# S5 mixer start-up: order of the first tile's lag products and input copies on TensorE and ScalarE

A Trainium2 kernel in raw Bass, reviewed for correctness before it was run.

## The reference

~~~python
import math
import jax, jax.numpy as jnp
from jax import lax
import numpy as np
D_MODEL = 1024
BATCH = 1
SEQ = 512
DEPTH = 2
N_MIXERS = 2
SSM_GROUP = 16
SSM_GROUPS = D_MODEL // SSM_GROUP
SSM_STATE = 64
CONV_WIDTH = 3
FFN_HIDDEN = ((8 * D_MODEL + 3 * 256 - 1) // (3 * 256)) * 256
N_SSM_LAYERS = (DEPTH + 1) // 2
N_CONV_LAYERS = DEPTH // 2
RMS_EPS = 1e-6
DT_MIN = 1e-3
DT_MAX = 1e-1
def rms_norm(x, g):
    x32 = x.astype(jnp.float32)
    y = x32 * lax.rsqrt(jnp.mean(x32 * x32, axis=-1, keepdims=True) + RMS_EPS)
    return (y * g.astype(jnp.float32)).astype(x.dtype)
def modulate(h, shift, scale):
    return h * (1.0 + scale) + shift
def _ssm_combine(e1, e2):
    a1r, a1i, b1r, b1i = e1
    a2r, a2i, b2r, b2i = e2
    ar = a2r * a1r - a2i * a1i
    ai = a2r * a1i + a2i * a1r
    br = a2r * b1r - a2i * b1i + b2r
    bi = a2r * b1i + a2i * b1r + b2i
    return (ar, ai, br, bi)
def s5_mixer(h, a_re, a_im, log_step, b_re, b_im, c_re, c_im, d, w_out):
    bsz, seqlen, _ = h.shape
    f32 = jnp.float32
    u = h.astype(f32).reshape(bsz, seqlen, SSM_GROUPS, SSM_GROUP)
    lr = jnp.minimum(a_re.astype(f32), -1e-4)
    li = a_im.astype(f32)
    dt = jnp.exp(log_step.astype(f32))[:, None]
    mag = jnp.exp(lr * dt)
    abr = mag * jnp.cos(li * dt)
    abi = mag * jnp.sin(li * dt)
    den = lr * lr + li * li
    qr = ((abr - 1.0) * lr + abi * li) / den
    qi = (abi * lr - (abr - 1.0) * li) / den
    br, bim = b_re.astype(f32), b_im.astype(f32)
    bbar_re = qr[..., None] * br - qi[..., None] * bim
    bbar_im = qr[..., None] * bim + qi[..., None] * br
    bu_re = jnp.einsum('blgh,gph->blgp', u, bbar_re)
    bu_im = jnp.einsum('blgh,gph->blgp', u, bbar_im)
    a_r = jnp.broadcast_to(abr[None, None], (1, seqlen, SSM_GROUPS, SSM_STATE))
    a_i = jnp.broadcast_to(abi[None, None], (1, seqlen, SSM_GROUPS, SSM_STATE))
    _, _, xr, xi = lax.associative_scan(_ssm_combine, (a_r, a_i, bu_re, bu_im), axis=1)
    y = (jnp.einsum('ghp,blgp->blgh', c_re.astype(f32), xr)
         - jnp.einsum('ghp,blgp->blgh', c_im.astype(f32), xi))
    y = y.reshape(bsz, seqlen, D_MODEL) + d.astype(f32) * h.astype(f32)
    y = jax.nn.gelu(y).astype(h.dtype)
    val, gate = jnp.split(y @ w_out, 2, axis=-1)
    return val * jax.nn.sigmoid(gate)
def short_conv_mixer(h, w_in, conv_w, w_out):
    bg, cg, v = jnp.split(h @ w_in, 3, axis=-1)
    cv = cg * v
    conv = lax.conv_general_dilated(
        cv, conv_w[:, None, :].astype(cv.dtype), window_strides=(1,),
        padding=[(CONV_WIDTH - 1, 0)], dimension_numbers=('NWC', 'WIO', 'NWC'),
        feature_group_count=D_MODEL)
    return (bg * conv) @ w_out
def swiglu(h, w_in, w_out):
    g, u = jnp.split(h @ w_in, 2, axis=-1)
    return (jax.nn.silu(g) * u) @ w_out
def first_inputs(seed: int = 0) -> dict:
    key = jax.random.key(seed)
    ks = jax.random.split(key, 24)
    D, G, P, H, F = D_MODEL, SSM_GROUPS, SSM_STATE, SSM_GROUP, FFN_HIDDEN
    nrm = jax.random.normal
    x = nrm(ks[0], (BATCH, SEQ, D), jnp.float32)
    c = nrm(ks[1], (BATCH, D), jnp.float32)
    norm1_g = 1.0 + 0.02 * nrm(ks[2], (DEPTH, D), jnp.float32)
    norm2_g = 1.0 + 0.02 * nrm(ks[3], (DEPTH, D), jnp.float32)
    w_ada = 0.5 * D ** -0.5 * nrm(ks[4], (DEPTH, D, 6 * D), jnp.float32)
    b_ada = 0.01 * nrm(ks[5], (DEPTH, 6 * D), jnp.float32)
    n_idx = jnp.arange(P, dtype=jnp.float32)
    ssm_a_re = -0.5 + 0.01 * nrm(ks[6], (N_SSM_LAYERS, G, P), jnp.float32)
    ssm_a_im = math.pi * n_idx + 0.01 * nrm(ks[7], (N_SSM_LAYERS, G, P), jnp.float32)
    ssm_log_step = jax.random.uniform(ks[8], (N_SSM_LAYERS, G), jnp.float32,
                                      math.log(DT_MIN), math.log(DT_MAX))
    ssm_b_re = (2 * H) ** -0.5 * nrm(ks[9], (N_SSM_LAYERS, G, P, H), jnp.float32)
    ssm_b_im = (2 * H) ** -0.5 * nrm(ks[10], (N_SSM_LAYERS, G, P, H), jnp.float32)
    ssm_c_re = (2 * P) ** -0.5 * nrm(ks[11], (N_SSM_LAYERS, G, H, P), jnp.float32)
    ssm_c_im = (2 * P) ** -0.5 * nrm(ks[12], (N_SSM_LAYERS, G, H, P), jnp.float32)
    ssm_d = nrm(ks[13], (N_SSM_LAYERS, D), jnp.float32)
    ssm_w_out = D ** -0.5 * nrm(ks[14], (N_SSM_LAYERS, D, 2 * D), jnp.float32)
    conv_w_in = D ** -0.5 * nrm(ks[15], (N_CONV_LAYERS, D, 3 * D), jnp.float32)
    conv_w = CONV_WIDTH ** -0.5 * nrm(ks[16], (N_CONV_LAYERS, CONV_WIDTH, D), jnp.float32)
    conv_w_out = D ** -0.5 * nrm(ks[17], (N_CONV_LAYERS, D, D), jnp.float32)
    w_ffn_in = D ** -0.5 * nrm(ks[18], (DEPTH, D, 2 * F), jnp.float32)
    w_ffn_out = F ** -0.5 * nrm(ks[19], (DEPTH, F, D), jnp.float32)
    final_g = 1.0 + 0.02 * nrm(ks[20], (D,), jnp.float32)
    return {"x": x, "c": c, "norm1_g": norm1_g, "norm2_g": norm2_g,
            "w_ada": w_ada, "b_ada": b_ada,
            "ssm_a_re": ssm_a_re, "ssm_a_im": ssm_a_im, "ssm_log_step": ssm_log_step,
            "ssm_b_re": ssm_b_re, "ssm_b_im": ssm_b_im,
            "ssm_c_re": ssm_c_re, "ssm_c_im": ssm_c_im,
            "ssm_d": ssm_d, "ssm_w_out": ssm_w_out,
            "conv_w_in": conv_w_in, "conv_w": conv_w, "conv_w_out": conv_w_out,
            "w_ffn_in": w_ffn_in, "w_ffn_out": w_ffn_out, "final_g": final_g}
def first_block(x, c, norm1_g, norm2_g, w_ada, b_ada,
              ssm_a_re, ssm_a_im, ssm_log_step, ssm_b_re, ssm_b_im,
              ssm_c_re, ssm_c_im, ssm_d, ssm_w_out,
              conv_w_in, conv_w, conv_w_out,
              w_ffn_in, w_ffn_out, final_g):
    c_act = jax.nn.silu(c)
    for i in range(DEPTH):
        mods = c_act @ w_ada[i] + b_ada[i]
        sh1, sc1, g1, sh2, sc2, g2 = [m[:, None, :] for m in jnp.split(mods, 6, axis=-1)]
        h = modulate(rms_norm(x, norm1_g[i]), sh1, sc1)
        j = i // N_MIXERS
        if i % N_MIXERS == 0:
            mix = s5_mixer(h, ssm_a_re[j], ssm_a_im[j], ssm_log_step[j],
                           ssm_b_re[j], ssm_b_im[j], ssm_c_re[j], ssm_c_im[j],
                           ssm_d[j], ssm_w_out[j])
        else:
            mix = short_conv_mixer(h, conv_w_in[j], conv_w[j], conv_w_out[j])
        x = x + g1 * mix
        h = modulate(rms_norm(x, norm2_g[i]), sh2, sc2)
        x = x + g2 * swiglu(h, w_ffn_in[i], w_ffn_out[i])
    return rms_norm(x, final_g)
N_ATTN_LAYERS = (DEPTH + 1) // 2
N_HGRN_LAYERS = DEPTH // 2
ATTN_HEAD_DIM = 64
ATTN_HEADS = D_MODEL // ATTN_HEAD_DIM
DILATED_PATTERNS = ((128, 1), (512, 4), (2048, 16))
N_GROUPS = len(DILATED_PATTERNS)
ROPE_THETA = 10000.0
HGRN_EXPAND = 128
HGRN_HEADS = D_MODEL // HGRN_EXPAND
HGRN_DK = HGRN_EXPAND
HGRN_DV = D_MODEL // HGRN_HEADS
HGRN_CHUNK = 64
D_FF = 4 * D_MODEL
LN_EPS = 1e-5
DEEPNORM_ALPHA = (2 * DEPTH) ** 0.25
DEEPNORM_BETA = (8 * DEPTH) ** -0.25
F32 = jnp.float32
def layer_norm(x, g, b):
    xf = x.astype(F32)
    mu = jnp.mean(xf, axis=-1, keepdims=True)
    var = jnp.mean(jnp.square(xf - mu), axis=-1, keepdims=True)
    return ((xf - mu) * lax.rsqrt(var + LN_EPS) * g.astype(F32) + b.astype(F32)).astype(x.dtype)
def rotary(x, pos):
    e = x.shape[-1]
    half = e // 2
    inv = ROPE_THETA ** (-jnp.arange(half, dtype=F32) * (2.0 / e))
    ang = pos.astype(F32)[:, None] * inv[None, :]
    cos = jnp.cos(ang)[None, :, None, :]
    sin = jnp.sin(ang)[None, :, None, :]
    xf = x.astype(F32)
    x1, x2 = xf[..., :half], xf[..., half:]
    return jnp.concatenate([x1 * cos - x2 * sin, x2 * cos + x1 * sin], axis=-1).astype(x.dtype)
def dilated_window_attention(q, k, v, window, dilation):
    B, S, H, E = q.shape
    blk = window // dilation
    span = dilation * blk
    s_pad = -(-S // span) * span
    n = s_pad // dilation
    nb = n // blk
    pad = ((0, 0), (0, s_pad - S), (0, 0), (0, 0))
    def to_blocks(t):
        t = jnp.pad(t, pad).reshape(B, n, dilation, H, E).transpose(0, 2, 1, 3, 4)
        return t.reshape(B * dilation, nb, blk, H, E)
    def with_prev(t):
        prev = jnp.pad(t, ((0, 0), (1, 0), (0, 0), (0, 0), (0, 0)))[:, :-1]
        return jnp.concatenate([prev, t], axis=2)
    qb, kb, vb = to_blocks(q), to_blocks(k), to_blocks(v)
    kk, vv = with_prev(kb), with_prev(vb)
    s = jnp.einsum('znqhe,znkhe->znhqk', qb, kk).astype(F32) * (E ** -0.5)
    qi = jnp.arange(blk)[:, None]
    kj = jnp.arange(2 * blk)[None, :]
    dist = qi + blk - kj
    in_band = (dist >= 0) & (dist <= blk)
    kabs = jnp.arange(nb)[:, None, None] * blk + kj[None] - blk
    valid = in_band[None] & (kabs >= 0)
    s = jnp.where(valid[None, :, None], s, -jnp.inf)
    m = jnp.max(s, axis=-1, keepdims=True)
    p = jnp.exp(s - m)
    l = jnp.sum(p, axis=-1, keepdims=True)
    o = jnp.einsum('znhqk,znkhe->znqhe', (p / l).astype(v.dtype), vv)
    lse = (m + jnp.log(l))[..., 0].transpose(0, 1, 3, 2)
    def from_blocks(t):
        t = t.reshape(B, dilation, n, *t.shape[3:]).swapaxes(1, 2)
        return t.reshape(B, s_pad, *t.shape[3:])[:, :S]
    return from_blocks(o), from_blocks(lse)
def dilated_attention_mixer(x, w_in, w_out):
    B, S, _ = x.shape
    proj = (x @ w_in).reshape(B, S, N_GROUPS, 3, ATTN_HEADS, ATTN_HEAD_DIM)
    pos = jnp.arange(S)
    outs, lses = [], []
    for g, (window, dilation) in enumerate(DILATED_PATTERNS):
        q = rotary(proj[:, :, g, 0], pos)
        k = rotary(proj[:, :, g, 1], pos)
        o, lse = dilated_window_attention(q, k, proj[:, :, g, 2], window, dilation)
        outs.append(o)
        lses.append(lse)
    wts = jax.nn.softmax(jnp.stack(lses, axis=0), axis=0)
    o = jnp.einsum('gbsh,gbshe->bshe', wts, jnp.stack(outs, axis=0).astype(F32))
    return o.reshape(B, S, ATTN_HEADS * ATTN_HEAD_DIM).astype(x.dtype) @ w_out
def forget_lower_bounds(lb_logits):
    c = jnp.cumsum(jax.nn.softmax(lb_logits.astype(F32), axis=0), axis=0)
    return c - c[0]
def hgrn2_mixer(x, w_in, w_out, norm_g, lb):
    B, S, _ = x.shape
    H, K, V, C = HGRN_HEADS, HGRN_DK, HGRN_DV, HGRN_CHUNK
    nc = S // C
    q_raw, f_raw, i_raw = jnp.split(x @ w_in, [H * K, 2 * H * K], axis=-1)
    z = f_raw.astype(F32)
    log_f = jnp.logaddexp(jnp.log(lb), jnp.log1p(-lb) + jax.nn.log_sigmoid(z))
    key = (1.0 - lb) * jax.nn.sigmoid(-z)
    q = jax.nn.silu(q_raw.astype(F32))
    v = i_raw.astype(F32)
    def chunks(t, d):
        return t.reshape(B, nc, C, H, d).transpose(0, 3, 1, 2, 4)
    q, key, log_f, v = chunks(q, K), chunks(key, K), chunks(log_f, K), chunks(v, V)
    b = jnp.cumsum(log_f, axis=3)
    q_dec = q * jnp.exp(b)
    k_dec = key * jnp.exp(-b)
    causal = jnp.tril(jnp.ones((C, C), dtype=bool))
    a = jnp.where(causal, jnp.einsum('bhcid,bhcjd->bhcij', q_dec, k_dec), 0.0)
    o_intra = jnp.einsum('bhcij,bhcje->bhcie', a, v)
    b_last = b[:, :, :, -1:, :]
    kv = jnp.einsum('bhcjd,bhcje->bhcde', key * jnp.exp(b_last - b), v)
    chunk_decay = jnp.exp(b_last[:, :, :, 0, :])
    def step(state, inp):
        dec, kv_c = inp
        return dec[..., None] * state + kv_c, state
    s0 = jnp.zeros((B, H, K, V), F32)
    _, states = lax.scan(step, s0, (jnp.moveaxis(chunk_decay, 2, 0), jnp.moveaxis(kv, 2, 0)))
    o_inter = jnp.einsum('bhcid,cbhde->bhcie', q_dec, states)
    o = (o_intra + o_inter).transpose(0, 2, 3, 1, 4).reshape(B, S, H, V)
    o = o * lax.rsqrt(jnp.mean(o * o, axis=-1, keepdims=True) + RMS_EPS) * norm_g.astype(F32).reshape(H, V)
    return o.reshape(B, S, H * V).astype(x.dtype) @ w_out
def squared_relu_mlp(x, w_up, w_down):
    return jnp.square(jax.nn.relu(x @ w_up)) @ w_down
def second_inputs(seed: int = 0) -> dict:
    key = jax.random.key(seed)
    ks = jax.random.split(key, 13)
    d_attn_in = N_GROUPS * 3 * ATTN_HEADS * ATTN_HEAD_DIM
    d_attn_out = ATTN_HEADS * ATTN_HEAD_DIM
    d_hgrn_in = 2 * HGRN_HEADS * HGRN_DK + HGRN_HEADS * HGRN_DV
    d_hgrn_out = HGRN_HEADS * HGRN_DV
    nrm = lambda k, shape, scale: jax.random.normal(k, shape, F32) * scale
    return {
        'x': nrm(ks[0], (BATCH, SEQ, D_MODEL), 1.0),
        'attn_w_in': nrm(ks[1], (N_ATTN_LAYERS, D_MODEL, d_attn_in), D_MODEL ** -0.5),
        'attn_w_out': nrm(ks[2], (N_ATTN_LAYERS, d_attn_out, D_MODEL), d_attn_out ** -0.5 * DEEPNORM_BETA),
        'hgrn_w_in': nrm(ks[3], (N_HGRN_LAYERS, D_MODEL, d_hgrn_in), D_MODEL ** -0.5),
        'hgrn_w_out': nrm(ks[4], (N_HGRN_LAYERS, d_hgrn_out, D_MODEL), d_hgrn_out ** -0.5 * DEEPNORM_BETA),
        'hgrn_norm_g': 1.0 + nrm(ks[5], (N_HGRN_LAYERS, d_hgrn_out), 0.02),
        'lb_logits': nrm(ks[6], (DEPTH, HGRN_HEADS * HGRN_DK), 0.1),
        'ln_mix_g': 1.0 + nrm(ks[7], (DEPTH, D_MODEL), 0.02),
        'ln_mix_b': nrm(ks[8], (DEPTH, D_MODEL), 0.02),
        'ln_ffn_g': 1.0 + nrm(ks[9], (DEPTH, D_MODEL), 0.02),
        'ln_ffn_b': nrm(ks[10], (DEPTH, D_MODEL), 0.02),
        'ffn_w_up': nrm(ks[11], (DEPTH, D_MODEL, D_FF), D_MODEL ** -0.5),
        'ffn_w_down': nrm(ks[12], (DEPTH, D_FF, D_MODEL), D_FF ** -0.5 * DEEPNORM_BETA),
    }
def second_block(x, attn_w_in, attn_w_out, hgrn_w_in, hgrn_w_out, hgrn_norm_g, lb_logits,
              ln_mix_g, ln_mix_b, ln_ffn_g, ln_ffn_b, ffn_w_up, ffn_w_down):
    lbs = forget_lower_bounds(lb_logits)
    for i in range(DEPTH):
        j = i // N_MIXERS
        if i % N_MIXERS == 0:
            y = dilated_attention_mixer(x, attn_w_in[j], attn_w_out[j])
        else:
            y = hgrn2_mixer(x, hgrn_w_in[j], hgrn_w_out[j], hgrn_norm_g[j], lbs[i])
        x = layer_norm(DEEPNORM_ALPHA * x + y, ln_mix_g[i], ln_mix_b[i])
        y = squared_relu_mlp(x, ffn_w_up[i], ffn_w_down[i])
        x = layer_norm(DEEPNORM_ALPHA * x + y, ln_ffn_g[i], ln_ffn_b[i])
    return x
def setup_inputs(seed=0):
    out = dict(first_inputs(seed))
    for name, value in second_inputs(seed + 1).items():
        if name != "x":
            out[name + "_2"] = value
    return out
def reference(
    x, c, norm1_g, norm2_g, w_ada, b_ada, ssm_a_re, ssm_a_im, ssm_log_step, ssm_b_re, ssm_b_im,
    ssm_c_re, ssm_c_im, ssm_d, ssm_w_out, conv_w_in, conv_w, conv_w_out, w_ffn_in, w_ffn_out,
    final_g, attn_w_in_2, attn_w_out_2, hgrn_w_in_2, hgrn_w_out_2, hgrn_norm_g_2, lb_logits_2,
    ln_mix_g_2, ln_mix_b_2, ln_ffn_g_2, ln_ffn_b_2, ffn_w_up_2, ffn_w_down_2,
):
    x = first_block(
        x, c, norm1_g, norm2_g, w_ada, b_ada, ssm_a_re, ssm_a_im, ssm_log_step, ssm_b_re,
        ssm_b_im, ssm_c_re, ssm_c_im, ssm_d, ssm_w_out, conv_w_in, conv_w, conv_w_out, w_ffn_in,
        w_ffn_out, final_g,
    )
    return second_block(
        x, attn_w_in_2, attn_w_out_2, hgrn_w_in_2, hgrn_w_out_2, hgrn_norm_g_2, lb_logits_2,
        ln_mix_g_2, ln_mix_b_2, ln_ffn_g_2, ln_ffn_b_2, ffn_w_up_2, ffn_w_down_2,
    )
_drawn_inputs = setup_inputs
def setup_inputs(seed=0):
    import zlib
    import numpy as np
    out = dict(_drawn_inputs(seed))
    spreads = {}
    factors = {'norm1_g': 4.498,
     'norm2_g': 6.319,
     'b_ada': 2.91,
     'ssm_a_re': 64.0,
     'ssm_a_im': 47.384,
     'ssm_log_step': 55.64,
     'ssm_b_re': 64.0,
     'ssm_b_im': 64.0,
     'ssm_c_re': 64.0,
     'ssm_c_im': 64.0,
     'final_g': 2.819,
     'hgrn_norm_g_2': 24.077,
     'lb_logits_2': 8.0}
    for name, (base, spread) in spreads.items():
        noise = np.random.default_rng([zlib.crc32(name.encode()), seed]).standard_normal(out[name].shape)
        drawn = base * np.exp(spread * noise) if base else spread * noise
        out[name] = __import__('jax').numpy.asarray(drawn.astype(out[name].dtype))
    for name, factor in factors.items():
        out[name] = (out[name] * factor).astype(out[name].dtype)
    return out
~~~

## The kernel before

This version passed the check below.

Parts that the change does not touch are left out, as marked.

~~~python
import itertools
import math
from contextlib import ExitStack
import numpy as np
from concourse import mybir
from concourse.alu_op_type import AluOpType as ALU
F32 = mybir.dt.float32
F32R = mybir.dt.float32r
BF16 = mybir.dt.bfloat16
I32 = mybir.dt.int32
ACT = mybir.ActivationFunctionType
AX = mybir.AxisListType
P = 128
D = 1024
T = 512
KT = D // P
HALF = 4 * 512
FFN0 = 2816
FFN1 = 4096
DFF_CHUNKS0 = (8, 8, 6)
CL = 8
NC_S5 = T // CL
ALPHA = 4 ** 0.25
RMS_EPS, LN_EPS = 1e-6, 1e-5
N_ADA = 24
N_ADA_PE = 8
ADA2 = [8, 12, 13, 9, 14, 15, 10, 11, 16, 17, 18, 19] + list(range(20, 2 * N_ADA))
ADA2_END = (3, 7, 10, 12)
NEG = -1.0e30
KEY0 = (0, 0, 32, 64)
P_SSM = 0
P_FFN_A = P_SSM + 4
P_CONV = P_FFN_A + 17
P_CONVO = P_CONV + 8
P_FFN_B = P_CONVO + 2
P_ATTN = P_FFN_B + 17
P_ATTNO = P_ATTN + 24
P_FFN_C = P_ATTNO + 2
P_HGRN = P_FFN_C + 16
P_HGRNO = P_HGRN + 10
P_FFN_D = P_HGRNO + 2
N_PAIRS = P_FFN_D + 16
# ... lines 43 to 49 left out
HB = ((6, 0), (6, 0), (6, 4), (6, 4))
HO = ((6, 2), (6, 2), (6, 4), (6, 4))
HG_Q_ACC = (2, 0, 0, 0)
H2 = T // 2
LAST = {1: P_FFN_A - 1, 2: P_CONV - 1, 3: P_FFN_B - 1, 4: P_ATTN - 1, 5: P_FFN_C - 1, 6: P_HGRN - 1, 7: P_FFN_D - 1, 8: N_PAIRS - 1}
LN_INDEX = {5: 0, 6: 1, 7: 2, 8: 3}
# ... lines 56 to 85 left out
def build(nc, xT, xU, cT, cC, adap, adaw, bada, norms, s5a, s5bc, s5d, wstream, convw, lnp, hgn, lbl,
          rot, masks, hmask, consts, jsel, gsel, out):
    with ExitStack() as ctx:
        masks = masks.bitcast(BF16)
        def sem(name):
            return ctx.enter_context(nc.semaphore(name))
        def sb(name, shape, dt=F32, c=ctx):
            return c.enter_context(nc.sbuf_tensor(name, shape, dt))
        X = sb("X", [P, KT, T])
        cst = sb("cst", [P, 3 * P + 4])
        ident, ones_d, ones_h = cst[:, 0:P], cst[:, P:2 * P], cst[:, 2 * P:3 * P]
        MODS = sb("MODS", [P, 96])
        NRM = sb("NRM", [P, 5, KT])
        AM = sb("AM", [P, 4, KT])
        LNP = sb("LNP", [P, 8, KT])
        CW = sb("CW", [P, 3, KT])
        HG = sb("HG", [P, KT])
        LB = sb("LB", [P, 4, KT])
# ... lines 104 to 118 left out
        PS = ctx.enter_context(nc.psum_tensor("PS", [P, 8, 512], F32))
# ... lines 120 to 124 left out
        FG = sb("FG", [P, 2, 4, 8, 16], c=s5)
        Bb = sb("Bb", [P, 2, 2, 64], c=s5)
        pad = sb("pad", [P, 256], c=s5)
        AB_U = sb("AB_U", [P, 8, 16], c=s5)
        S5A = sb("S5A", [P, 3, 32], c=s5)
        prmi = sb("prmi", [P, 32], I32, c=s5)
        XU = sb("XU", [P, 64, NC_S5], c=s5)
        BC = sb("BC", [P, 4, 32, 16], c=s5)
        RHO = sb("RHO", [P, 32, NC_S5], c=s5)
# ... lines 134 to 137 left out
        PH = sb("PH", [P, 7, 32], c=s5)
        SH = sb("SH", [P, 7, 32], c=s5)
        ct = sb("ct", [P, 2 * T], c=s5)
        GS = sb("GS", [P, P + 8], c=s5)
# ... lines 142 to 145 left out
        CS = sb("CS", [P, 2, 32, NC_S5], c=s5)
        AP_ = sb("AP_", [P, 2, 9, 32], c=s5)
        QP = sb("QP", [P, 2, 8, 32], c=s5)
        nid = sb("nid", [P, P], F32R, c=s5)
        FT = sb("FT", [P, 2, 4, P], c=s5)
        KPX = sb("KPX", [48, 8 * 240], c=s5)
        KP = KPX[0:16, :].rearrange("p (g n) -> p g n", g=8)
        SD = KPX[32:48, 0:8 * P].rearrange("p (t n) -> p t n", t=8)
        MT = sb("MT", [P, 2, 8, P], c=s5)
        JS = MT[0:1, 0, :, :]
# ... lines 156 to 180 left out
        SQA = nv[:, 1, :]
        at = ExitStack()
        ROT = tmp[:, 2:4, :]
        MK = sb("MK", [P, 4, 512], BF16, c=at)
        QK = sb("QK", [P, 6, T], c=at)
        V0 = sb("V0", [P, 6, P], c=at)
        V12 = sb("V12", [P, 4, 2 * P], c=at)
        QKT = ([QKb[x // 2][:, x % 2, :] for x in range(6)], [QK[:, x, :] for x in range(6)])
        swp = (mu, Rn)
        Pr = (nv[:, 0, :], sq[:, 0, :])
        PTX = (QKb[3][:, :, :], nv[:, 1:3, :])
# ... lines 192 to 196 left out
        HM = sb("HM", [P, 4, P], c=hg)
        RST = sb("RST", [P, T], c=hg)
# ... lines 199 to 212 left out
        HV = sb("HV", [P, 4, 256], c=hg)
        SS = sb("SS", [P, 7, P], c=hg)
# ... lines 215 to 337 left out
        QPP = PS[:, 0, 0:384].rearrange("p (c j i) -> p c j i", c=2, j=8)
# ... lines 339 to 352 left out
        HID = {"A": 0, "CV": 22, "B": 30, "C": 52, "D": 84}
# ... lines 354 to 358 left out
            sp.dma_start(X[:, :, :], xT).then_inc(x_in, 16)
            sp.dma_start(cst[:, 0:3 * P], consts[:, :]).then_inc(cst_in, 16)
            for a in range(2):
                sp.dma_start(raw[:, a, :], adap[a]).then_inc(raw_in[a], 16)
            sp.dma_start(BC[:, :, :, :], s5bc).then_inc(bc_in, 16)
            for i in range(4):
                sp.dma_start(ada_land[i][:, :], adap[2 + i]).then_inc(land_in[i], 16)
            for dst, src in ((NRM[:, :, :], norms), (bada_s[:, :], bada[:, 0:48]), (SD, s5d), (GS[:, :], gsel)):
                sp.dma_start(dst, src).then_inc(consts_in, 16)
            for a in range(6, N_ADA_PE):
                sp.wait_ge(ada_pe, a - 5)
                sp.dma_start(raw[:, a % 2, :], adap[a]).then_inc(raw_in[a % 2], 16)
            sp.dma_start(XU[:, 0:16, :], xU[:, 0:16, :]).then_inc(xu_in, 16)
            sp.dma_start(XU[:, 16:64, :], xU[:, 16:64, :]).then_inc(xu2_in, 16)
            for dst, src in ((LNP[:, :, :], lnp), (CW[:, :, :], convw), (HG[:, :], hgn), (LB[:, 0:2, :], lbl)):
                sp.dma_start(dst, src).then_inc(late_in, 16)
            def load(p, widths):
                for h in range(2):
                    if isinstance(p, int) and p == 0:
                        sp.wait_ge(ada_pe, N_ADA_PE - 1 + h)
                    else:
                        sp.wait_ge(split_l, 2 * p - 1 + h)
                    sp.dma_start(raw[:, h, 0:widths[h]], wstream[p][:, h * HALF:h * HALF + widths[h]]).then_inc(raw_in[h], 16)
            def load_run(first, end):
                with sp.Fori(0, end - first) as i:
                    load(first + i, half_width(first))
            def load_swiglu(first):
                load_run(first, first + 15)
                load(first + 15, half_width(first + 15))
                load(first + 16, half_width(first + 16))
            load(0, half_width(0))
            sp.wait_ge(s5_s["kz"], 1)
            for t in range(KT):
                sp.wait_ge(s5_s["kc"], t + 1)
                if t >= 2:
                    sp.wait_ge(s5_s["inter"], t - 1)
                for j in range(CL):
                    sp.dma_start(MT[16 * j:16 * j + 16, t % 2, :, :], KP[:, :, 16 * j:16 * j + P]).then_inc(s5_s["mt"], 16)
            load_run(1, P_FFN_A)
            load_swiglu(P_FFN_A)
            load_run(P_CONV, P_CONVO)
            load_run(P_CONVO, P_FFN_B)
            load_swiglu(P_FFN_B)
            load(P_ATTN, half_width(P_ATTN))
            load(P_ATTN + 1, half_width(P_ATTN + 1))
            sp.wait_ge(hid_l, HID["C"])
            for dst, src in ((ROT[:, :, :], rot[:, :, :]), (MK[:, :, :], masks[:, :, :])):
                sp.dma_start(dst, src).then_inc(late_in, 16)
            load_run(P_ATTN + 2, P_ATTNO)
            load_run(P_ATTNO, P_FFN_C + 2)
            sp.wait_ge(nm_x, tiles_done(5, 7, 1))
            for dst, src in ((HM[:, :, :], hmask[:, 0:4 * P].rearrange("p (r k) -> p r k", r=4)), (RST[:, :], hmask[:, 4 * P:4 * P + T])):
                sp.dma_start(dst, src).then_inc(late_in, 16)
            load_run(P_FFN_C + 2, P_HGRN)
            load(P_HGRN, half_width(P_HGRN))
            load_run(P_HGRN + 1, P_HGRNO - 1)
            load_run(P_HGRNO - 1, N_PAIRS)
            sp.wait_ge(nm_l, normed_done(8, 7, 0))
            sp.dma_start(out[:, :, half(0)], X[:, :, half(0)]).then_inc(out_done, 16)
            for k in range(0, KT, 2):
                if k < 6:
                    sp.wait_ge(nm_l, normed_done(8, k + 1, 1))
                else:
                    sp.wait_ge(nm_y, 2)
                sp.dma_start(out[:, k:k + 2, half(1)], X[:, k:k + 2, half(1)]).then_inc(out_done, 16)
            sp.wait_ge(out_done, 16 * 5)
        @block.tensor
        def _(pe):
            mm = nc.tensor.matmul
            def norm_sums(n, h):
                ln, b, c = LN_INDEX.get(n), norm_bank(n, h), half(h)
                pe.wait_ge(nm_x, tiles_done(n, 7, h))
                if h == 0:
                    if ln is not None:
                        pe.wait_ge(nm_xs, 2 * ln + 1)
                        mm(PS[:, b + 1, c], ones_d, nv[:, 0, c], start=True, stop=True).then_inc(nm_mean, 1)
                    pe.wait_ge(nm_sa, square_adds_done(n, 7, 0))
                    mm(PS[:, b, c], ones_d, SQA[:, c], start=True, stop=True).then_inc(nm_mm, 1)
                    return
                pe.wait_ge(nm_sa, square_adds_done(n, 6, h))
                mm(PS[:, b, c], ones_d, SQA[:, c], start=True, stop=False)
                if ln is not None:
                    pe.wait_ge(nm_xs, 2 * ln + h + 1)
                    mm(PS[:, b + 1, c], ones_d, nv[:, 0, c], start=True, stop=False)
                    mm(PS[:, b + 1, c], ones_d, X[:, KT - 1, c], start=False, stop=True).then_inc(nm_mean, 1)
                pe.wait_ge(nm_sq, squares_done(n, 7, h))
                mm(PS[:, b, c], ones_d, sq[:, 1, c], start=False, stop=True).then_inc(nm_mm, 1)
            pe.wait_ge(cst_in, 16)
            for k in range(KT):
                pe.wait_ge(nm_sq, k + 1)
                mm(PS[:, 7, :], ones_d, sq[:, k % 2, :], start=k == 0, stop=k == KT - 1).then_inc(nm_mm, 1)
            pe.wait_ge(s5_s["cact"], 1)
            for k in range(N_ADA_PE):
                if k == N_ADA_PE - 3:
                    pe.wait_ge(js_in, 16)
                    pe.wait_ge(s5_s["rn"], 1)
                    rr = Rn[0:1, :].rearrange("p (c j) -> p j c", j=CL)
                    for j in range(CL):
                        last = mm(PS[:, 5, 0:NC_S5], JS[:, j, :], rr[:, j, :], start=j == 0, stop=j == CL - 1)
                    last.then_inc(s5_s["ru"], 1)
                if 2 <= k < 6:
                    pe.wait_ge(land_in[k - 2], 16)
                    w = ada_land[k - 2][:, :]
                else:
                    pe.wait_ge(raw_in[k % 2], 16 if k < 2 else 32)
                    w = raw[:, k % 2, :]
                for a in range(4):
                    last = mm(PS[32 * a:32 * a + 32, 3, :], csb[:, k, :], w[:, a * T:(a + 1) * T], start=k == 0, stop=k == KT - 1, skip_group_check=True)
                last.then_inc(ada_pe, 1)
            pe.wait_ge(s5_s["row"], 1)
            for j in range(4):
                last = mm(PS[:, 4, 4 * j:4 * j + 4], arow[:, j * P:(j + 1) * P], ident.rearrange("p (a x) -> p a x", a=4)[:, :, 0], start=True, stop=True)
            last.then_inc(s5_s["col"], 1)
            def s5_transposes(t, c):
                pe.wait_ge(s5_s[("f", "f1")[c]], t + 1)
                if t or c:
                    pe.wait_ge(s5_s["ftc"], 2 * t + c)
                for i in range(4):
                    last = nc.tensor.transpose(PS[:, 1, i * P:(i + 1) * P], Ft[:, t % 2, c, i, :, :].rearrange("p j h -> p (j h)"), ident)
                last.then_inc(s5_s["tr"], 1)
            def s5_lags(t):
                b = t % 2
                pe.wait_ge(s5_s["bb"], t + 1)
                pe.wait_ge(s5_s["e"], t + 1)
                if t:
                    pe.wait_ge(s5_s["kc"], t)
                else:
                    pe.wait_ge(consts_in, 16 * 4)
                for c in range(2):
                    for i in range(4):
                        for e in range(2):
                            r = slice(64 * e, 64 * e + 64)
                            mm(PS[0:16, 2 + e, i * P:(i + 1) * P], Bb[r, b, c, 16 * i:16 * i + 16], Et[r, b, c, 0:8, i, :],
                               start=c == 0 and i == 0, stop=False, skip_group_check=True)
                for e in range(2):
                    last = mm(PS[0:16, 2 + e, :].rearrange("p (i n) -> p i n", i=4)[:, :, 0:16], ident[32:48, 32:48],
                              SD[:, t, 64 * e:64 * e + 64].rearrange("p (i h) -> p i h", i=4), start=False, stop=True, skip_group_check=True)
                last.then_inc(s5_s["kx"], 1)
            def s5_increments(t):
                pe.wait_ge(s5_s["ftc"], 2 * t + 2)
                for i in range(4):
                    pe.wait_ge(s5_s["u"], 8 * t + 2 * i + 2)
                    for c in range(2):
                        for e in range(2):
                            last = mm(PS[64 * e:64 * e + 64, 4, c * 256 + i * 64:c * 256 + i * 64 + 64],
                                      FT[:, c, i, 64 * e:64 * e + 64], U_s[:, t % 4, 4 * e + i, :], start=True, stop=True)
                last.then_inc(s5_s["inc"], 1)
            s5_transposes(0, 0)
            pe.wait_ge(s5_s["ab"], 1)
            mm(PS[:, 5, P:2 * P], GS[:, 0:P], ABg[:, :, :].rearrange("p g a -> p (g a)"), start=True, stop=True).then_inc(s5_s["sel"], 1)
            s5_transposes(0, 1)
            s5_increments(0)
            s5_lags(0)
            s5_transposes(1, 0)
            s5_transposes(1, 1)
            def s5_low(t):
                pe.wait_ge(s5_s["gh"], t + 1)
                if t == 0:
                    pe.wait_ge(s5_s["nid"], 1)
                mm(PS[:, 7, :], nid[:, :], Gh[:, t, :], start=False, stop=True, skip_group_check=True).then_inc(s5_s["lm"], 1)
            def s5_chunks(t):
                pe.wait_ge(s5_s["mt"], 16 * CL * (t + 1))
                for i in range(4):
                    for e in range(2):
                        last = mm(PS[64 * e:64 * e + 64, 5, i * P:(i + 1) * P], U_s[:, t % 4, 4 * e + i, :], MT[:, t % 2, 4 * e + i, :],
                                  start=False, stop=True, skip_group_check=True)
                last.then_inc(s5_s["inter"], 1)
            def s5_back(t):
                pe.wait_ge(s5_s["yi"], t + 1)
                if t:
                    pe.wait_ge(s5_s["gl"], t)
                yp = PS[:, 7, :].rearrange("p (c j) -> p c j", j=CL)
                for j in range(CL):
                    for e in range(2):
                        r = slice(64 * e, 64 * e + 64)
                        last = mm(yp[r, :, j], Yi[r, j, :, :].rearrange("p g h -> p (g h)"), ident[r, 64 * e:64 * e + 64],
                                  start=j == 0, stop=True, skip_group_check=True)
                last.then_inc(s5_s["y"], 1)
            def ssm_first(k):
                pe.wait_ge(s5_s["gl"], k + 1)
                for m in range(4):
                    c0 = (k // 4) * HALF + (k % 4) * 512 + m * P
                    o = PS[:, m, :]
                    mm(o, Wh[:, 0, c0:c0 + P], Gl[:, k, :], start=k == 0, stop=False)
                    mm(o, Wl[:, 0, c0:c0 + P], Gh[:, k, :], start=False, stop=False)
                    last = mm(o, Wh[:, 0, c0:c0 + P], Gh[:, k, :], start=False, stop=k == KT - 1)
                    if k == KT - 1:
                        last.then_inc(acc_ready, 1)
            for t in range(KT):
                b = t % 2
                pe.wait_ge(s5_s["xin"], t + 1)
                pe.wait_ge(s5_s["abu"], 1)
                if t:
                    pe.wait_ge(s5_s["yi"], t)
                for i in range(4):
                    for c in range(2):
                        for e in range(2):
                            r = slice(64 * e, 64 * e + 64)
                            last = mm(PS[r, 5, i * P:(i + 1) * P], Xin[r, c, i, 0:NC_S5], Et[r, b, c, 1:9, i, :],
                                      start=i == 0 and c == 0, stop=False, skip_group_check=True)
                last.then_inc(s5_s["ie"], 1)
                if t + 1 < KT:
                    s5_increments(t + 1)
                if t:
                    s5_low(t - 1)
                if t + 1 < KT:
                    s5_lags(t + 1)
                    s5_chunks(t)
                    if t + 2 < KT:
                        s5_transposes(t + 2, 0)
                    s5_back(t)
                    if t + 2 < KT:
                        s5_transposes(t + 2, 1)
            pe.wait_ge(s5_s["kc"], KT)
            pe.wait_ge(split_l, 1)
            for k in range(4):
                ssm_first(k)
            s5_chunks(KT - 1)
            pe.wait_ge(split_l, 2)
            ssm_first(4)
            s5_back(KT - 1)
            ssm_first(5)
            s5_low(KT - 1)
            ssm_first(6)
            ssm_first(7)
            def wait_pair(p):
                pe.wait_ge(split_l, 2 * p + 2)
                if not isinstance(p, int) or p >= 2:
                    pe.wait_ge(free_act, p - 1)
                    pe.wait_ge(free_dve, p - 1)
            def product(p, s, kt, nt, xh, xl, by_k=False, ready=None, lead=4):
                wait_pair(p)
                w = nt * P
                def one(k, m):
                    if ready is not None and m == 0:
                        ready(k)
                    c0 = (k // 4) * HALF + (k % 4) * w + m * P
                    o = PS[:, 4 * s + m, :]
                    mm(o, Wh[:, s, c0:c0 + P], xl[:, k, :], start=k == 0, stop=False)
                    mm(o, Wl[:, s, c0:c0 + P], xh[:, k, :], start=False, stop=False)
                    last = mm(o, Wh[:, s, c0:c0 + P], xh[:, k, :], start=False, stop=k == kt - 1)
                    if k == kt - 1:
                        last.then_inc(acc_ready, 1 if m < nt - 1 else 5 - nt)
                if by_k:
                    for k in range(lead):
                        for m in range(nt):
                            one(k, m)
                    for m in range(nt):
                        for k in range(lead, kt):
                            one(k, m)
                else:
                    for m in range(nt):
                        for k in range(kt):
                            one(k, m)
            def first_product(p, nt, n, lead):
                wait_pair(p)
                s, w = p % 2, nt * P
                def one(k, m, c):
                    c0 = (k // 4) * HALF + (k % 4) * w + m * P
                    o = PS[:, 4 * s + m, c]
                    mm(o, Wh[:, s, c0:c0 + P], Hl[:, k, c], start=k == 0, stop=False)
                    mm(o, Wl[:, s, c0:c0 + P], Hh[:, k, c], start=False, stop=False)
                    return mm(o, Wh[:, s, c0:c0 + P], Hh[:, k, c], start=False, stop=k == KT - 1)
                for k in range(KT):
                    if k == 3:
                        norm_sums(n, 1)
                    pe.wait_ge(nm_l, normed_done(n, k, 0))
                    for m in range(nt):
                        one(k, m, half(0))
                for k in range(lead):
                    pe.wait_ge(nm_l, normed_done(n, k, 1))
                    for m in range(nt):
                        one(k, m, half(1))
# ... lines 632 to 1047 left out
        def _(act):
            o = Order(act, a_ord)
            A = nc.scalar.activation
# ... lines 1051 to 1079 left out
                    act.wait_ge(at_s["s"], 28)
                w = half_width(p)[h]
                nc.scalar.copy(w_high(p, h, w), raw[:, h, 0:w]).then_inc(split_h, 1)
            SECOND = {2: P_CONV + 1, 5: P_FFN_C + 1, 7: P_FFN_D + 1}
            def ahead(p):
                if p + 1 in SECOND.values():
                    split_half(p + 1, 1)
                elif p + 1 < N_PAIRS:
                    split(p + 1, half_width(p + 1))
            def normed(n, h, ks, shift):
                c = half(h)
                for k in ks:
                    act.wait_ge(nm_t, normed_done(n, k, h))
                    if shift is None:
                        nc.scalar.copy(class_half(Hh[:, k, :], h), X[:, k, c].rearrange("p (n r) -> p n r", r=4)).then_inc(nm_h, 1)
                        continue
                    t = tmp[:, k % 4, c]
                    if n == 8:
                        if h and k >= 4:
                            t = centred(0)[:, k - 4, :]
                        A(X[:, k, c], t, ACT.Identity, bias=shift(k), scale=LNP[:, 6, k:k + 1]).then_inc(nm_l, 1)
                        continue
                    A(Hh[:, k, c], t, ACT.Identity, bias=shift(k)).then_inc(nm_h, 1)
                    if n in LN_INDEX:
                        A(X[:, k, c], t, ACT.Identity, bias=shift(k)).then_inc(nm_xb, 1)
            def norm(n, shift=None):
                nc.scalar.preload_act_table_set("natural_log_exp_and_others")
                squares(n, range(4))
                squares(n, range(4, KT), 0)
                if n == 2:
                    act.wait_ge(s5_s["mods"], 2)
                rsqrt_estimate(n, 0)
                normed(n, 0, (0, 1), shift)
                squares(n, (4, 5), 1)
                normed(n, 0, (2, 3), shift)
                squares(n, (6, 7), 1)
                normed(n, 0, (4, 5), shift)
                if n == 4:
                    split_half(P_ATTN + 1, 0)
                    rsqrt_estimate(n, 1)
                    normed(n, 0, (6, 7), shift)
                    split_half(P_ATTN + 1, 1)
                else:
                    normed(n, 0, (6, 7), shift)
                    if n == 8:
                        act.wait_ge(nm_mean, 2 * LN_INDEX[8] + 2)
                        A(mu[:, half(1)], PS[:, norm_bank(8, 1) + 1, half(1)], ACT.Square).then_inc(nm_m2, 1)
                    rsqrt_estimate(n, 1)
                if n in SECOND:
                    split_half(SECOND[n], 0)
                normed(n, 1, range(KT - 2 if n == 8 else KT), shift)
                if n in LN_INDEX and n < 8:
                    act.wait_ge(nm_xb, 16 * (LN_INDEX[n] + 1))
            act.wait_ge(c_in, 16)
            A(csb[:, :, :], cs[:, :].rearrange("p (k o) -> p k o", o=1).broadcast_to([P, KT, 32]), ACT.Silu).then_inc(s5_s["cact"], 1)
            nc.scalar.preload_act_table(ACT.Sin)
            act.wait_ge(x_in, 16)
            squares(0, range(2))
            act.wait_ge(s5_s["prm_v"], 1)
            A(PS[:, 0, 0:224], PH[:, :, :].rearrange("p k i -> p (k i)"), ACT.Sin).then_inc(s5_s["prm_a"], 1)
            A(SH[:, :, :], PH[:, :, :], ACT.Sin, scale=0.5).then_inc(s5_s["prm_a"], 1)
            nc.scalar.preload_act_table_set("natural_log_exp_and_others")
            squares(0, range(2, KT))
            act.wait_ge(nm_v, 1)
            o.link(A(yv[:, :], PS[:, 7, :], ACT.Ln))
            o.link(A(PS[:, 5, :], yv[:, :], ACT.Exp, scale=-0.5))
            A(yv[:, :], PS[:, 5, :], ACT.Square).then_inc(nm_r0, 1)
            act.wait_ge(s5_s["prm_v"], 2)
            nc.scalar.copy(RHO[:, :, 1:], prm[:, 12, :].rearrange("p (i o) -> p i o", o=1).broadcast_to([P, 32, NC_S5 - 1])).then_inc(rho_done, 1)
            act.wait_ge(cst_in, 16)
            nc.scalar.mul(nid[:, :], ident, -1.0).then_inc(s5_s["nid"], 1)
            act.wait_ge(ada_pe, N_ADA_PE)
            nc.scalar.copy(arow[:, :], PS[:, 3, :]).then_inc(s5_s["row"], 1)
            def s5_ft(t, c):
                if t and c == 0:
                    act.wait_ge(s5_s["inc"], t)
                act.wait_ge(s5_s["tr"], 2 * t + c + 1)
                nc.scalar.copy(FT[:, c, :, :].rearrange("p i s -> p (i s)"), PS[:, 1, :]).then_inc(s5_s["ftc"], 1)
            def s5_bb(t):
                if t >= 2:
                    act.wait_ge(s5_s["kx"], t - 1)
                nc.scalar.copy(Bb[:, t % 2].rearrange("p c (i h) -> p c i h", i=4), Ft[:, t % 2, :, :, 0, :])
                nc.scalar.copy(Et[:, t % 2, :, 0, :, :], BC[:, 2:4, 4 * t:4 * t + 4, :]).then_inc(s5_s["bb"], 1)
            def s5_k(t):
                act.wait_ge(s5_s["kx"], t + 1)
                if t:
                    act.wait_ge(s5_s["mt"], 16 * CL * t)
                nc.scalar.copy(KP[:, :, 112:240], PS[0:16, 2:4, :].rearrange("p b (i n) -> p (b i) n", i=4)).then_inc(s5_s["kc"], 1)
            def s5_uu(t):
                if t == 0:
                    act.wait_ge(s5_s["abu"], 1)
                act.wait_ge(s5_s["xu"], t + 1)
                for i in range(4):
                    for g in (i, 4 + i):
                        A(U_s[:, t % 4, g, :], U_s[:, t % 4, g, :], ACT.Identity, scale=AB_U[:, g, t:t + 1], bias=AB_U[:, g, 8 + t:9 + t]).then_inc(s5_s["u"], 1)
            def s5_yi(t):
                act.wait_ge(s5_s["inter"], t + 1)
                if t:
                    act.wait_ge(s5_s["y"], t)
                nc.scalar.copy(Yi[:, :, :, :].rearrange("p j g h -> p g j h"),
                               PS[:, 5, :].rearrange("p (g j h) -> p g j h", g=4, j=8)).then_inc(s5_s["yi"], 1)
            def s5_gelu(t):
                act.wait_ge(s5_s["y"], t + 1)
                o.link(A(PS[:, 7, :], PS[:, 7, :], ACT.Gelu_apprx_tanh))
                nc.scalar.copy(Gh[:, t, :], PS[:, 7, :]).then_inc(s5_s["gh"], 1)
            def s5_gl(t):
                act.wait_ge(s5_s["lm"], t + 1)
                nc.scalar.copy(Gl[:, t, :], PS[:, 7, :]).then_inc(s5_s["gl"], 1)
            def split_first(h):
                act.wait_ge(raw_in[h], 16 * 3)
                nc.scalar.copy(w_high(0, h, HALF), raw[:, h, :]).then_inc(split_h, 1)
            def cast_second(h):
                if h == 0:
                    act.wait_ge(s5_s["xin"], KT)
                    act.wait_ge(s5_s["e"], KT)
                    act.wait_ge(s5_s["f"], KT)
                act.wait_ge(raw_in[h], 16 * 4)
                nc.scalar.copy(w_high(P_SSM + 1, h, HALF), raw[:, h, :]).then_inc(split_h, 1)
            act.wait_ge(bc_in, 16)
            s5_ft(0, 0)
            s5_ft(0, 1)
            s5_uu(0)
            s5_bb(0)
            act.wait_ge(s5_s["dbl"], 1)
            nc.scalar.copy(QPP[:, :, :, :], QP[:, :, :, 8:32]).then_inc(s5_s["qpp"], 1)
            s5_uu(1)
            s5_ft(1, 0)
            s5_k(0)
            s5_ft(1, 1)
            s5_bb(1)
            for t in range(KT):
                if t + 2 < KT:
                    s5_uu(t + 2)
                if t:
                    s5_gl(t - 1)
                if t == KT - 2:
                    split_first(0)
                if t + 1 < KT:
                    s5_k(t + 1)
                if t == KT - 1:
                    act.wait_ge(c1_in, 16 * 2)
                    A(c_act1[:, :], c_act1[:, :], ACT.Silu).then_inc(c2_act, 1)
                    nc.scalar.preload_act_table_set("gelu_apprx_tanh_and_others")
                    cast_second(0)
                s5_yi(t)
                if t + 2 < KT:
                    s5_ft(t + 2, 0)
                if t == KT - 2:
                    split_first(1)
                if t == KT - 1:
                    cast_second(1)
                s5_gelu(t)
                if t + 2 < KT:
                    s5_ft(t + 2, 1)
                    s5_bb(t + 2)
            s5_gl(KT - 1)
            act.wait_ge(s5_s["gl"], KT)
            for j in range(4):
                p = P_SSM + j
                if j:
                    ahead(p)
                    squares(1, range(2 * j - 2, 2 * j))
                for m in range(2):
                    if j:
                        act.wait_ge(hid_f, 2 * (j - 1) + m + 1)
                    if j < 3:
                        act.wait_ge(acc_ready, 4 * p + 3 + m)
                        A(tmp[:, m, :], PS[:, 4 * (p % 2) + 2 + m, :], ACT.Sigmoid).then_inc(hid_t, 1)
                    else:
                        act.wait_ge(acc_half, m + 1)
                        A(tmp[:, m, half(0)], half_tile(p, 0, 2 * m + 1), ACT.Sigmoid).then_inc(hid_t, 1)
                if j < 3:
                    act.wait_ge(hid_t, 2 * j + 2)
                    act.sem_inc(free_act, 1)
            def gate_half1(m):
                p = P_SSM + 3
                act.wait_ge(acc_ready, 4 * p + 2 * m + 2)
                A(tmp[:, m, half(1)], half_tile(p, 1, 2 * m + 1), ACT.Sigmoid).then_inc(hid_t, 1)
            def shift1(k):
                return MODS[:, 24 + k:25 + k]
            nc.scalar.preload_act_table_set("natural_log_exp_and_others")
            squares(1, (6, 7), 0)
            act.wait_ge(s5_s["mods"], 1)
            rsqrt_estimate(1, 0)
            normed(1, 0, (0, 1), shift1)
            gate_half1(0)
            squares(1, (6,), 1)
            normed(1, 0, (2, 3), shift1)
            gate_half1(1)
            act.wait_ge(hid_t, 10)
            act.sem_inc(free_act, 1)
            nc.scalar.preload_act_table_set("natural_log_exp_and_others")
            squares(1, (7,), 1)
            normed(1, 0, range(4, KT), shift1)
            rsqrt_estimate(1, 1)
            normed(1, 1, range(KT), shift1)
            hc = [10, 0]
            def act_free(n_hid_t):
                act.wait_ge(hid_t, n_hid_t)
                act.sem_inc(free_act, 1)
            def up_pair(p, func, g0, nt):
                ahead(p)
                for m in range(nt):
                    t = hc[1] + m
                    act.wait_ge(acc_ready, 4 * p + m + 1)
                    if t >= 4:
                        act.wait_ge(hid_l, t - 3)
                    A(tmp[:, t % 4, :], PS[:, 4 * (p % 2) + m, :], func).then_inc(hid_t, 1)
                hc[0] += nt
                act_free(hc[0])
                for m in range(nt):
                    t = hc[1] + m
                    act.wait_ge(hid_f, 10 + t + 1)
                    nc.scalar.copy(Gh[:, g0 + m, :], tmp[:, t % 4, :]).then_inc(hid_h, 1)
                hc[1] += nt
            def down_pair(p):
                ahead(p)
                act.sem_inc(free_act, 1)
            def swiglu(p0):
                p = p0
                for tiles in DFF_CHUNKS0:
                    for j in range(tiles // 2):
                        up_pair(p, ACT.Silu, 2 * j, 2)
                        p += 1
                    for _ in range(2):
                        down_pair(p)
                        p += 1
            swiglu(P_FFN_A)
            norm(2, lambda k: MODS[:, 48 + k:49 + k])
            for j in range(8):
                p = P_CONV + j
                t = hc[1]
                ahead(p)
                act.wait_ge(acc_ready, 4 * p + 2)
                act.wait_ge(hid_l, t)
                A(tmp[:, 2, :], PS[:, 4 * (p % 2) + 1, :], ACT.Identity).then_inc(hid_t, 1)
                hc[0] += 1
                act_free(hc[0])
                act.wait_ge(hid_f, 10 + t + 1)
                nc.scalar.copy(Gh[:, j, :], tmp[:, 3, :]).then_inc(hid_h, 1)
                hc[1] += 1
                if j == 3:
                    act.wait_ge(lb_diff, 1)
                    o.link(A(LB[:, 3, :], LB[:, 2, :], ACT.Sigmoid, scale=-1.0))
                    A(LB[:, 2, :], LB[:, 2, :], ACT.Sigmoid).then_inc(lb_done, 1)
            for j in range(2):
                down_pair(P_CONVO + j)
            norm(3, lambda k: MODS[:, 72 + k:73 + k])
# ... lines 1328 to 1501 left out
        def _(dve):
            o = Order(dve, v_ord)
            V_ = nc.vector
            TT, TS, STT = V_.tensor_tensor, V_.tensor_scalar, V_.scalar_tensor_tensor
# ... lines 1506 to 1525 left out
            MAGIC = 12582912.0
# ... lines 1527 to 1654 left out
            def s5_states(t):
# ... lines 1656 to 1659 left out
                S, Q = (PS[:, bank, :].rearrange("p (x n) -> p x n", x=2) for bank in (4, 6))
# ... lines 1661 to 1781 left out
            NORM = {
# ... lines 1783 to 1790 left out
            AHEAD = 3
# ... lines 1792 to 2366 left out
def layout(x, c, norm1_g, norm2_g, w_ada, b_ada, ssm_a_re, ssm_a_im, ssm_log_step, ssm_b_re, ssm_b_im, ssm_c_re, ssm_c_im,
# ... lines 2368 to 2463 left out
    a["rot"] = np.ascontiguousarray(np.stack([np.tile(cosr, (4, 1)), np.concatenate([-sinr, sinr, -sinr, sinr])], 1))
# ... lines 2465 to 2477 left out
    h[:, 0:4 * P] = np.tile(hm, (1, 4))
# ... lines 2479 to 2491 left out
NAMES = ["xT", "xU", "cT", "cC", "adap", "adaw", "bada", "norms", "s5a", "s5bc", "s5d", "wstream", "convw", "lnp", "hgn", "lbl",
         "rot", "masks", "hmask", "consts", "jsel", "gsel"]
def kernel(**inputs):
# ... lines 2495 to 2499 left out
    for name in NAMES:
        arr = arrays[name]
        feed[name] = arr
        args.append(nc.dram_tensor(name, arr.shape, mybir.dt.from_np(arr.dtype), kind="ExternalInput").ap())
    o = nc.dram_tensor("yT", (P, KT, T), F32, kind="ExternalOutput").ap()
# ... lines 2505 to 2509 left out
~~~

## The change

The change shortens the start of the S5 pipeline. On TensorE the real half of tile 0's lag products is issued before `s5_increments(0)` and the imaginary half after it, so the array has work while ScalarE scales the inputs. ScalarE therefore runs `s5_bb(0)` right after the first `s5_ft` copy. It also drains tile 0's lag result with `s5_k(0)` before it starts on tile 1's transposes, so the MT DMAs can begin sooner.

~~~diff
--- before.py
+++ after.py
@@ -475,22 +475,24 @@
                     pe.wait_ge(s5_s["ftc"], 2 * t + c)
                 for i in range(4):
                     last = nc.tensor.transpose(PS[:, 1, i * P:(i + 1) * P], Ft[:, t % 2, c, i, :, :].rearrange("p j h -> p (j h)"), ident)
                 last.then_inc(s5_s["tr"], 1)
-            def s5_lags(t):
+            def s5_lags(t, parts=(0, 1)):
                 b = t % 2
                 pe.wait_ge(s5_s["bb"], t + 1)
                 pe.wait_ge(s5_s["e"], t + 1)
                 if t:
                     pe.wait_ge(s5_s["kc"], t)
                 else:
                     pe.wait_ge(consts_in, 16 * 4)
-                for c in range(2):
+                for c in parts:
                     for i in range(4):
                         for e in range(2):
                             r = slice(64 * e, 64 * e + 64)
                             mm(PS[0:16, 2 + e, i * P:(i + 1) * P], Bb[r, b, c, 16 * i:16 * i + 16], Et[r, b, c, 0:8, i, :],
                                start=c == 0 and i == 0, stop=False, skip_group_check=True)
+                if parts[-1] == 0:
+                    return
                 for e in range(2):
                     last = mm(PS[0:16, 2 + e, :].rearrange("p (i n) -> p i n", i=4)[:, :, 0:16], ident[32:48, 32:48],
                               SD[:, t, 64 * e:64 * e + 64].rearrange("p (i h) -> p i h", i=4), start=False, stop=True, skip_group_check=True)
                 last.then_inc(s5_s["kx"], 1)
@@ -506,10 +508,11 @@
             s5_transposes(0, 0)
             pe.wait_ge(s5_s["ab"], 1)
             mm(PS[:, 5, P:2 * P], GS[:, 0:P], ABg[:, :, :].rearrange("p g a -> p (g a)"), start=True, stop=True).then_inc(s5_s["sel"], 1)
             s5_transposes(0, 1)
+            s5_lags(0, (0,))
             s5_increments(0)
-            s5_lags(0)
+            s5_lags(0, (1,))
             s5_transposes(1, 0)
             s5_transposes(1, 1)
             def s5_low(t):
                 pe.wait_ge(s5_s["gh"], t + 1)
@@ -1196,16 +1199,16 @@
                 act.wait_ge(raw_in[h], 16 * 4)
                 nc.scalar.copy(w_high(P_SSM + 1, h, HALF), raw[:, h, :]).then_inc(split_h, 1)
             act.wait_ge(bc_in, 16)
             s5_ft(0, 0)
+            s5_bb(0)
             s5_ft(0, 1)
             s5_uu(0)
-            s5_bb(0)
             act.wait_ge(s5_s["dbl"], 1)
             nc.scalar.copy(QPP[:, :, :, :], QP[:, :, :, 8:32]).then_inc(s5_s["qpp"], 1)
             s5_uu(1)
+            s5_k(0)
             s5_ft(1, 0)
-            s5_k(0)
             s5_ft(1, 1)
             s5_bb(1)
             for t in range(KT):
                 if t + 2 < KT:
~~~

## The check

The check is the build for the chip, then a run in the instruction-level simulator with its race detector on. The run must end, and the outputs must be finite and agree with the reference within bounds. The ways it can end:

A. it passes
B. a data race: two accesses to the same memory (SBUF, PSUM or DRAM) that nothing orders, a PSUM bank conflict among them
C. a semaphore race: a wait that different increments can meet, or an increment or clear that is not ordered with a wait and can change what the wait sees
D. deadlock or hang: instructions wait on each other for ever, whether the build finds the cycle, the simulator stops, or the run times out
E. NaN or inf turns up in an output or on the way
F. wrong values: finite, but they differ from the reference by more than the check allows
G. a read of memory that was never written or still holds another tile's data, or an access out of bounds
H. the build refuses the kernel: no space, an operand or instruction that the hardware rules do not allow, or a check of the builder such as low-precision accumulation
I. the chip stops the program with an error

## The review, before the run

**`Ft`, imaginary half (least trust).** `s5_bb(0)` copies `Ft[:, t % 2, :, :, 0, :]` into `Bb`. The third index is a full slice, so it reads both c = 0 and c = 1. For t = 0 the function has no wait of its own, because `if t >= 2` is false. Its ordering must come from what ScalarE waited for earlier.

The two halves of `Ft` are published by two semaphores: `pe.wait_ge(s5_s[("f", "f1")[c]], t + 1)`.

- Before: `s5_ft(0, 0)`, `s5_ft(0, 1)`, `s5_uu(0)`, `s5_bb(0)`. `s5_ft(0, 1)` waits `tr >= 2`. TensorE gives the second `tr` only after `f1 >= 1`, so the chain `f1` → `tr` = 2 → ScalarE covered c = 1.
- After: `s5_bb(0)` follows `s5_ft(0, 0)`, which waits `tr >= 1`. TensorE gives that after `f >= 1` alone. The `f1` wait comes later, after the `ab` wait and the `sel` matmul.

No other ScalarE wait before `s5_bb(0)` visibly covers the c = 1 write. `bc_in` is a DMA, and `ada_pe`, `prm_v` and `nm_v` belong to earlier stages. The read of `Ft[:, 0, 1, :, 0, :]` is therefore unordered with its writer, unless the hidden producer finishes c = 1 before it increments `f`. Two semaphores, waited in the order `f`, `ab`, `f1`, suggest the opposite. Every other `s5_bb` call, `s5_bb(1)` and `s5_bb(t + 2)`, still follows `s5_ft(., 1)`.

**Deadlock.** TensorE now waits `bb >= 1` and `e >= 1` before `s5_increments(0)`.
- `bb` needs only `tr >= 1`, already given.
- `s5_increments(0)` needs `ftc >= 2` and `u` up to 8. ScalarE supplies both without waiting for `inc` or `kx`.
- `s5_k(0)` waits `kx >= 1`, which TensorE gives before `s5_transposes(1, 0)` and without `ftc >= 3`.
- `s5_ft(1, 0)` waits `inc >= 1` and `tr >= 3`, both reachable.

The open point is the hidden producer of `e`. If it computes tile 0's `Et` after waiting for `inc`, there is a cycle. `e` has no visible need of `inc`, so this is a smaller risk.

**PSUM banks 2 and 3.** The c = 0 part opens each bank with `start=c == 0 and i == 0`. The c = 1 part and the `SD` matmuls accumulate with `start=False`. `s5_increments(0)` runs between them and writes bank 4 only, so no bit in banks 2 or 3 is cleared. Bank 3's ada result was read before `row`, which TensorE waited for. Earlier scratch use of bank 2 is not visible; the lags no longer follow the `u` waits, so a hidden user ordered only through those would be exposed.

**Counts.** `parts[-1] == 0` returns before the `kx` increment for `(0,)`, and `(1,)` falls through, so `kx` still rises once per tile. Default calls are unchanged. The repeated `bb`, `e` and `consts_in` waits are harmless. `kc`, `ftc`, `u` and `bb` totals are unchanged.

**`FT` and bank 1.** `s5_ft(1, 0)` still waits `inc >= 1` before it overwrites `FT[:, 0]`, and `s5_ft(1, 1)` follows it. `s5_transposes(1, 0)` waits `ftc >= 2`. Safe.

**`KP` and `MT`.** `s5_k(0)` is ordered by `kx`. SP waits `kz` and `kc` before the MT DMAs. `JS` shares `MT`, but its TensorE read precedes `kx` in program order, and `kc` follows `kx`. Safe.

**`Et` slot 0 and `Bb`.** `s5_bb(0)` writes index 0 from `BC`, covered by `bc_in`. TensorE reads after `bb`. Safe.

**Numerics, shapes, build.** The sum gets the same terms in the same order and no operand shape changes.

If the c = 1 data is late, the copy would also take unwritten or stale bytes.

Chances: A 0.22, B 0.61, C 0.01, D 0.09, E 0.01, F 0.02, G 0.03, H 0.005, I 0.005.

Forecast: B

## The result

The version failed with a data race.

~~~text
RaceCondition: Single-core race (core 0)
READ(Ft) without proper synchronization with prior op WRITE(Ft) which is DVE instruction #100, but this READ is only synchronized with DVE instructions through #97.
Prior Instruction I-18893 : DVE TensorScalarPtr wait:S[v_ord]>=93 out=[dt.float32@Ft_set+512:[[2048, 128], [1, 512]]] in=[dt.float32@PS_set+3072:[[4096, 128], [1, 512]], -1, dt.float32@rt_set:[[512, 128], [1, 512]]] op0=AluOpType.mult reverse0=False op1=AluOpType.subtract reverse1=False apply_transpose=False is_tensor_scalar_addr=False is_scalar_tensor_tensor=True is_tensor_tensor_scan=False negate_second_output=False  update:S[s5_f1]++1
Current Instruction I-15517 : ACT TensorCopy out=[dt.float32@Bb_set:[[256, 128], [1, 128]]] in=[dt.float32@Ft_set:[[2048, 128], [128, 8], [1, 16]]] 
  F
~~~

## The repair

A later version passed the same check. Against the failing version:

~~~diff
--- before.py
+++ after.py
@@ -1153,18 +1153,20 @@
             nc.scalar.mul(nid[:, :], ident, -1.0).then_inc(s5_s["nid"], 1)
             act.wait_ge(ada_pe, N_ADA_PE)
             nc.scalar.copy(arow[:, :], PS[:, 3, :]).then_inc(s5_s["row"], 1)
             def s5_ft(t, c):
                 if t and c == 0:
                     act.wait_ge(s5_s["inc"], t)
                 act.wait_ge(s5_s["tr"], 2 * t + c + 1)
                 nc.scalar.copy(FT[:, c, :, :].rearrange("p i s -> p (i s)"), PS[:, 1, :]).then_inc(s5_s["ftc"], 1)
             def s5_bb(t):
+                if t == 0:
+                    act.wait_ge(s5_s["f1"], 1)
                 if t >= 2:
                     act.wait_ge(s5_s["kx"], t - 1)
                 nc.scalar.copy(Bb[:, t % 2].rearrange("p c (i h) -> p c i h", i=4), Ft[:, t % 2, :, :, 0, :])
                 nc.scalar.copy(Et[:, t % 2, :, 0, :, :], BC[:, 2:4, 4 * t:4 * t + 4, :]).then_inc(s5_s["bb"], 1)
             def s5_k(t):
                 act.wait_ge(s5_s["kx"], t + 1)
                 if t:
                     act.wait_ge(s5_s["mt"], 16 * CL * t)
                 nc.scalar.copy(KP[:, :, 112:240], PS[0:16, 2:4, :].rearrange("p b (i n) -> p (b i) n", i=4)).then_inc(s5_s["kc"], 1)
~~~

## Why

**The fault.** The change moves `s5_bb(0)` ahead of `s5_ft(0, 1)` on ScalarE. Its first copy reads `Ft[:, t % 2, :, :, 0, :]`, whose full slice in the third position takes both c = 0 and c = 1. The two halves are published separately, as TensorE's `pe.wait_ge(s5_s[("f", "f1")[c]], t + 1)` shows.

For t = 0 the function had no wait of its own, since its only wait stands under `if t >= 2`. Its order came from its place in the queue:

- Before the change, `s5_ft(0, 1)` stood in front of it and waited `tr >= 2`. TensorE gives that second `tr` only after `f1 >= 1`.
- After the change, only `s5_ft(0, 0)` stands in front of it, with `tr >= 1`. TensorE gives that after `f >= 1`. Its wait on `f1` comes later, behind the `ab` wait.

**The message, in numbers.**

- The PSUM input `PS_set+3072` has rows of 4096 = 8 × 512, so offsets count elements.
- An `Ft` row is 2048 elements. One c half is 4 × 8 × 16 = 512 and one slot is 1024.
- The write at `Ft_set+512`, 512 long, is therefore slot 0, c = 1, and it carries `update:S[s5_f1]++1`.
- The read `[128, 8], [1, 16]` starts at 0 and takes eight runs of 16. The runs at 0 to 384 are c = 0. Those at 512, 640, 768 and 896 are c = 1 and fall in that write.
- The output is 128 elements at the start of `Bb`, which is slot 0.

Slot 0 serves every even t. The calls for t = 1 to 7, even and odd, all follow `s5_ft(t, 1)`, which waits `tr >= 2t + 2`, and TensorE reaches that only after `f1 >= t + 1`. Only t = 0 lost its cover. ScalarE's waits reached DVE instruction #97 and the write is #100.

**The repair.** It adds `if t == 0:` and `act.wait_ge(s5_s["f1"], 1)` inside `s5_bb`. The increment sits on the writing instruction itself, so the wait orders the copy after exactly the write named. This is a cure: it restores the missing dependency directly. The c = 0 half stays covered by `tr >= 1`. No such wait is needed for later t, as shown above.

The rest of the change has no part in the fault. The split of `s5_lags` into `(0,)` and `(1,)`, its call before `s5_increments(0)`, and `s5_k(0)` ahead of `s5_ft(1, 0)` are untouched by the repair's diff, and the repaired version passed. In that run the new order did not deadlock and no other race was reported.

**Not settled.** The DVE code that writes `Ft` is left out, so what #97 to #99 do is unknown. The runs do not show which bytes the copy took, or how much of the hoped-for overlap remains with the new wait.

## On a chip

Harm is possible: the Trainium skill, "Trainium Architecture — The Big Picture", says the engines run in parallel and synchronize only through semaphores, and that unsynchronized access to the same memory is a real hazard. If ScalarE's copy ran before the DVE write finished, the imaginary half of `Bb` slot 0 could hold old bytes and tile 0's lag products could be wrong; nothing shown says that the chip would report it. Whether the copy would win that race on a chip is a matter of timing that nothing shown measures.

## The review in hindsight

The review forecast B and named the cause. The deciding step was to ask what had ordered `s5_bb(0)` before the move: "the chain `f1` → `tr` = 2 → ScalarE covered c = 1". It then saw that `tr >= 1` stands on `f` alone. It also noticed that the copy's slice spans both halves and that the function has no wait for t = 0.

It kept 0.22 for a pass; the reservation it stated was that the hidden producer might finish c = 1 before raising `f`. The tool's `update:S[s5_f1]++1` on the c = 1 write, three instructions past #97, closes that point.

Two side doubts are answered by the repaired run, which keeps the same reordering. The producer of `e` did not form a cycle, and no hidden use of bank 2 was reported as a race. No real flaw in the argument shows.

## What to carry to other kernels

When an instruction is moved earlier in an engine's queue, list the waits it used to stand behind and ask which of its operands each one covered. An instruction with no wait of its own may depend wholly on its neighbours' waits, even those reached through another engine. Where a buffer is published in parts by several semaphores, compare the full slice of each reader with the parts already signalled at its new place. If one part is uncovered, make the reader wait on a semaphore whose count covers every write to that part.
